# A change to a kernel

A Trainium2 kernel in Tile. Each change is traced through the code before it is run; then its result is given, and at the end why.

## The inputs

From the reference program:

~~~python
D_MODEL = 1024
BATCH = 1
SEQ = 512
DEPTH = 2
GRID_W = 64
CTX_LEN = 256
CHUNK = 128
A_GROUPS = 4
A_W = D_MODEL // 2
A_GROUP_DIM = A_W // A_GROUPS
B_HEAD_DIM = 64
B_W = D_MODEL // 2
B_HEADS = B_W // B_HEAD_DIM
WIN_H = 8
WIN_W = 16
MIX_IN = 2 * A_W + 3 * B_W
MIX_OUT = A_W + B_W
CONV_K = 31
CONV_W = D_MODEL
FFN = 4 * D_MODEL
N_EVEN = (DEPTH + 1) // 2
N_ODD = DEPTH // 2
EPS = 1e-6
NEG = -1e30
kernel_name = "hybrid_gmlp_natten_conformer_dit"
_drawn_inputs = setup_inputs
def setup_inputs(seed: int = 0) -> dict:
    key = jax.random.key(seed)
    ks = jax.random.split(key, 24)
    f32 = jnp.float32
    nrm = lambda k, shape, s: jax.random.normal(k, shape, f32) * s
    D = D_MODEL
    return {
        "x": nrm(ks[0], (BATCH, SEQ, D), 1.0),
        "c": nrm(ks[1], (BATCH, D), 1.0),
        "ctx": nrm(ks[2], (BATCH, CTX_LEN, D), 1.0),
        "c_ctx": nrm(ks[3], (D,), 1.0),
        "w_mod": nrm(ks[4], (DEPTH, D, 6 * D), 0.5 * D ** -0.5),
        "b_mod": nrm(ks[5], (DEPTH, 6 * D), 0.02),
        "norm_g": 1.0 + nrm(ks[6], (DEPTH, 2, D), 0.05),
        "w_in": nrm(ks[7], (N_EVEN, D, MIX_IN), D ** -0.5),
        "w_out": nrm(ks[8], (N_EVEN, MIX_OUT, D), MIX_OUT ** -0.5),
        "ln_v_g": 1.0 + nrm(ks[9], (N_EVEN, A_W), 0.05),
        "w_sp": nrm(ks[10], (N_EVEN, A_GROUPS, CHUNK, CHUNK), CHUNK ** -0.5),
        "b_sp": 1.0 + nrm(ks[11], (N_EVEN, A_GROUPS, CHUNK), 0.1),
        "rpb": nrm(ks[12], (N_EVEN, B_HEADS, 2 * WIN_H - 1, 2 * WIN_W - 1), 0.1),
        "w_pw1": nrm(ks[13], (N_ODD, D, 2 * CONV_W), D ** -0.5),
        "b_pw1": nrm(ks[14], (N_ODD, 2 * CONV_W), 0.02),
        "w_dw": nrm(ks[15], (N_ODD, CONV_K, CONV_W), CONV_K ** -0.5),
        "b_dw": nrm(ks[16], (N_ODD, CONV_W), 0.02),
        "ln_c_g": 1.0 + nrm(ks[17], (N_ODD, CONV_W), 0.05),
        "ln_c_b": nrm(ks[18], (N_ODD, CONV_W), 0.02),
        "w_pw2": nrm(ks[19], (N_ODD, CONV_W, D), CONV_W ** -0.5),
        "b_pw2": nrm(ks[20], (N_ODD, D), 0.02),
        "w_ff1": nrm(ks[21], (DEPTH, D, FFN), D ** -0.5),
        "w_ff2": nrm(ks[22], (DEPTH, FFN, D), FFN ** -0.5),
        "final_g": 1.0 + nrm(ks[23], (D,), 0.05),
    }
def setup_inputs(seed=0):
    import zlib
    import numpy as np
    out = dict(_drawn_inputs(seed))
    spreads = {}
    factors = {'ctx': 129.424,
     'ln_v_g': 7.194,
     'b_sp': 3.472,
     'rpb': 52.464,
     'b_pw1': 8.0,
     'b_dw': 8.0,
     'ln_c_g': 6.062,
     'ln_c_b': 28.23,
     'b_pw2': 8.0,
     'c_ctx': 8.0}
    for name, (base, spread) in spreads.items():
        noise = np.random.default_rng([zlib.crc32(name.encode()), seed]).standard_normal(out[name].shape)
        drawn = base * np.exp(spread * noise) if base else spread * noise
        out[name] = __import__('jax').numpy.asarray(drawn.astype(out[name].dtype))
    for name, factor in factors.items():
        out[name] = (out[name] * factor).astype(out[name].dtype)
    return out
~~~

## The kernel

This version passes the check below. Parts that the changes do not touch are left out, as marked.

~~~python
import math
from collections import deque
from contextlib import ExitStack
import numpy as np
import concourse.bass as bass
import concourse.tile as tile
from concourse import mybir
from concourse._compat import with_exitstack
F32 = mybir.dt.float32
F32R = mybir.dt.float32r
AF = mybir.ActivationFunctionType
ALU = mybir.AluOpType
AX = mybir.AxisListType
P = 128
D = 1024
KC = D // P
T = 512
TC = 256
H = T // 2
EPS = 1e-6
NEG = -1e30
CONV_K = 31
PAD = CONV_K // 2
VECTOR_CONV = (1, 2, 3)
V_BMOD = 0
V_NG = V_BMOD + 96
V_FG = V_NG + 32
V_LNV = V_FG + 8
V_BPW1 = V_LNV + 4
V_WDW = V_BPW1 + 16
V_BDW = V_WDW + 8 * CONV_K
V_LCG = V_BDW + 8
V_LCB = V_LCG + 8
V_BPW2 = V_LCB + 8
NV = V_BPW2 + 8
C_ID = 0
C_ANTI = C_ID + P
C_HEAD = C_ANTI + P
C_TAP = C_HEAD + 2
C_MASK = C_TAP + 32
NC_ = C_MASK + 3 * 256
KSTART = [0, 8, 24, 32]
KKIND = [0, 1, 1, 2]
SHIFT = [0, -8, -8, -16]
@with_exitstack
def body(ctx: ExitStack, tc: tile.TileContext, I: dict, out: bass.AP):
# ... lines 47 to 49 left out
    cp = ctx.enter_context(tc.tile_pool(name="consts", bufs=1))
    wp = ctx.enter_context(tc.tile_pool(name="weights", bufs=1))
    bp = ctx.enter_context(tc.tile_pool(name="blocks", bufs=1))
    pp = ctx.enter_context(tc.tile_pool(name="psum", bufs=8, space=bass.MemoryType.PSUM))
    uid = [0]
    def nm(s):
        uid[0] += 1
        return f"{s}_{uid[0]}"
    def bank():
        return pp.tile([P, 512], F32, tag="ps", name=nm("ps"))
    def blk(dt=F32, s="b"):
        return bp.tile([P, 512], dt, tag="blk", name=nm(s), bufs=18)
    def slot(dt=F32, cols=512, s="t"):
        return bp.tile([P, cols], dt, tag="tmp", name=nm(s), bufs=6)
    def small(cols=8, s="sm"):
        return bp.tile([P, cols], F32, tag="small", name=nm(s), bufs=24)
    FULL = [(0, T)]
    HALVES = [(0, H), (H, T)]
    def mm3(ps, w, a, first, last):
        pe.matmul(ps, w[0], a[0], start=first, stop=False)
        pe.matmul(ps, w[1], a[0], start=False, stop=False)
        pe.matmul(ps, w[0], a[1], start=False, stop=last)
    def split(hi, lo, src, e=None, el=None):
        (e or act.copy)(hi, src)
        (el or dve).tensor_tensor(lo, src, hi.bitcast(F32), op=ALU.subtract)
    class Pieces:
        def __init__(self, parts):
            self.parts = parts
        def __getitem__(self, at):
            _, k, c = at
            return self.parts[k // 2][:, k % 2, c]
    class Weights:
        def __init__(self, srcs):
            self.srcs = srcs
            self.raws, self.his, self.extra = {}, {}, {}
            self.loaded = self.cut = self.used = self.freed = 0
        def load(self):
            n = self.loaded
            if n >= len(self.srcs):
                return
            self.loaded += 1
            t = wp.tile([P, KC, 256], F32, tag="raw", name=nm("raw"), bufs=2)
            sync.dma_start(t, self.srcs[n].rearrange("p (k c) -> p k c", c=256))
            self.raws[n] = t
        def piece(self, i, q, el=None):
            if q == 0:
                if i in self.extra:
                    parts = self.extra[i]()
                else:
                    hl = [wp.tile([P, KC, 256], F32R, tag=t, name=nm(t), bufs=2) for t in ("whi", "wlo")]
                    parts = [[t[:, 2 * j : 2 * j + 2, :] for j in range(4)] for t in hl]
                self.his[i] = tuple(Pieces(t) for t in parts)
            hi, lo = self.his[i]
            e = (dve, pool)[q % 2] if el == "both" else el
            split(hi.parts[q], lo.parts[q], self.raws[i][:, 2 * q : 2 * q + 2, :], el=e)
            self.cut += 1
            if q == 3:
                del self.raws[i]
                self.load()
        def pieces(self, n=1, el=None):
            for _ in range(n):
                i, q = divmod(self.cut, 4)
                held = sum(t not in self.extra for t in range(self.freed, i))
                if i >= self.loaded or (held > 1 and i not in self.extra):
                    return
                self.piece(i, q, el)
        def use(self):
            i = self.used
            self.used += 1
            while self.cut < 4 * (i + 1):
                before = self.cut
                self.pieces()
                assert self.cut > before
            return self.his.pop(i)
        def free(self):
            self.freed += 1
    ff_srcs = []
    for l in range(2):
        s = [I["w_ff1"][l, i] for i in range(4)]
        for g in range(1, 4):
            f1 = [I["w_ff1"][l, 4 * g + i] for i in range(4)]
            f2 = [I["w_ff2"][l, g - 1, i] for i in range(4)]
            s += [f1[0]] + (f2 + f1[1:] if g < 3 else f2[:3] + f1[1:] + f2[3:])
        ff_srcs.append(s + [I["w_ff2"][l, 3, i] for i in range(4)])
    w_in = I["w_in"]
    W = Weights([w_in[i] for i in (4, 5, 8, 9, 6, 7, 2, 3, 0, 1)] + [I["w_out"][i] for i in range(4)]
                + ff_srcs[0] + [I["w_pw1"][i] for i in range(8)] + [I["w_pw2"][i] for i in range(4)]
                + ff_srcs[1])
    aux = deque()
    def work(us):
        while aux and us > 0:
            queue = aux[0]
            cost, go = queue.popleft()
            go()
            us -= cost
            if not queue:
                aux.popleft()
            elif len(aux) > 1:
                aux[0], aux[1] = aux[1], aux[0]
    def steps(m, w, c, acts, evac, t0=0, t1=T, ks=range(KC), every=2):
        ks = list(ks)
        ps = bank()[:, : t1 - t0]
        for n, k in enumerate(ks):
            mm3(ps, (w[0][:, k, c : c + P], w[1][:, k, c : c + P]),
                (acts[k][0][:, t0:t1], acts[k][1][:, t0:t1]), n == 0, n == len(ks) - 1)
            if n % every == every - 1 and n < len(ks) - 1:
                yield
        evac(m, ps, t0, t1)
        yield
    def run(gen):
        for _ in gen:
            pass
    def together(ms, acts, evac, t0=0, t1=T, ks=range(KC), hook=None):
        ks = list(ks)
        pss = [bank()[:, : t1 - t0] for _ in ms]
        for n, k in enumerate(ks):
            a = acts[k][0][:, t0:t1], acts[k][1][:, t0:t1]
            for (m, w, c), ps in zip(ms, pss):
                pe.matmul(ps, w[0][:, k, c : c + P], a[0], start=n == 0, stop=False)
                pe.matmul(ps, w[1][:, k, c : c + P], a[0], start=False, stop=False)
            for (m, w, c), ps in zip(ms, pss):
                pe.matmul(ps, w[0][:, k, c : c + P], a[1], start=False, stop=n == len(ks) - 1)
            if hook:
                hook(n)
        return [lambda m=m, ps=ps: evac(m, ps, t0, t1) for (m, w, c), ps in zip(ms, pss)]
    def chunk(m, w, c, acts, evac, us, ks=range(KC), t0=0, t1=T, np_=2, el=None):
        ks = list(ks)
        ps = bank()[:, : t1 - t0]
        for n, k in enumerate(ks):
            mm3(ps, (w[0][:, k, c : c + P], w[1][:, k, c : c + P]),
                (acts[k][0][:, t0:t1], acts[k][1][:, t0:t1]), n == 0, n == len(ks) - 1)
        W.pieces(np_, el)
        work(us)
        evac(m, ps, t0, t1)
    ma = ExitStack()
    mpa = ma.enter_context(tc.tile_pool(name="mixer_a", bufs=1))
    def aslot(dt=F32, s="a"):
        return mpa.tile([P, 512], dt, tag="ablk", name=nm(s), bufs=12)
    cc = slot(cols=KC * 32, s="cc").rearrange("p (k m) -> p k m", m=32)
    sync.dma_start(cc, I["cc"])
    x0 = []
    for k in range(KC):
        t = aslot(s="x0")
        x0.append(t)
        sync.dma_start(t, I["xT"][:, k, :])
    st = ExitStack()
    sp = st.enter_context(tc.tile_pool(name="start", bufs=1))
    wmA = []
    def graw():
        return wp.tile([P, 2048], F32, tag="graw", name=nm("graw"), bufs=1)
    def load_wmA(i):
        w = graw() if i == 0 else sp.tile([P, 2048], F32, name=f"wmA{i}")
        sync.dma_start(w, I["wmA"][i])
        wmA.append(w.rearrange("p (k n) -> p k n", k=2))
    vec = cp.tile([P, NV], F32, name="vec")
    sync.dma_start(vec, I["vec"])
    kon = cp.tile([P, NC_], F32, name="kon")
    sync.dma_start(kon[:, :C_MASK], I["kon"][:, :C_MASK])
    for i in range(4):
        load_wmA(i)
    W.load()
    W.load()
    for i in range(4, 8):
        load_wmA(i)
    ctile = []
    for k in range(0, KC, 2):
        t = aslot(s="ctx")
        sync.dma_start(t.rearrange("p (a b) -> p a b", b=TC), I["ctxT"][:, k : k + 2, :])
        ctile += [t[:, :TC], t[:, TC:]]
    sync.dma_start(kon[:, C_MASK:], I["kon"][:, C_MASK:])
    ident = kon[:, C_ID : C_ID + P]
    anti = kon[:, C_ANTI : C_ANTI + P]
    ones = cp.tile([P, P], F32, name="ones")
    pool.memset(ones, 1.0)
    epsc = cp.tile([P, 1], F32, name="epsc")
    pool.memset(epsc, EPS)
    expo = cp.tile([P, 2], F32, name="expo")
    pool.memset(expo, -0.5)
    eps4 = cp.tile([P, 1], F32, name="eps4")
    pool.memset(eps4, 4 * EPS)
    def vcol(base, i, n=1):
        return vec[:, base + i : base + i + n]
    def preload(func):
        act.activation(small(1, "pre"), epsc, func)
    mods = {}
    class SumSq:
        def __init__(self, e=None):
            self.acc = self.late = None
            self.e = e or dve
        def add(self, src, t0, t1):
            if self.acc is None:
                self.acc = blk(s="acc")
                self.done = 0
            if self.done < t1:
                assert self.done == t0
                self.done = t1
                act.activation(self.acc[:, t0:t1], src, AF.Square)
                return
            sq = slot(cols=t1 - t0, s="sq")
            act.activation(sq, src, AF.Square)
            self.flush()
            self.late = sq, t0, t1
        def flush(self):
            if self.late:
                sq, t0, t1 = self.late
                self.e.tensor_tensor(self.acc[:, t0:t1], self.acc[:, t0:t1], sq, op=ALU.add)
                self.late = None
        def total(self, t0, t1):
            self.flush()
            self.ps = bank()[:, : t1 - t0]
            pe.matmul(self.ps, ones, self.acc[:, t0:t1], start=True, stop=True)
        def rstd(self, t0, t1):
            r = slot(cols=t1 - t0, s="rstd")
            act.activation(r, self.ps, AF.Sqrt, bias=epsc, scale=1.0 / D)
            dve.reciprocal(r, r)
            return r
    def gain(norm, s):
        t = small(8, "gs")
        dve.scalar_tensor_tensor(t, s, 1.0, vcol(V_NG, norm * 8, 8), op0=ALU.add, op1=ALU.mult)
        return t
    def modulate(items, r, alt):
        low = None
        for k, (src, gs, sh, hi, lo) in enumerate(items):
            t = slot(cols=src.shape[-1], s="t")
            dve.scalar_tensor_tensor(t, src, gs, r, op0=ALU.mult, op1=ALU.mult)
            if alt(k):
                act.activation(t, t, AF.Identity, bias=sh)
                act.copy(hi, t)
            else:
                act.activation(hi, t, AF.Identity, bias=sh)
            if low:
                low()
            def low(t=t, sh=sh, hi=hi, lo=lo, k=k):
                if alt(k):
                    pool.tensor_tensor(lo, t, hi.bitcast(F32), op=ALU.subtract)
                else:
                    dve.scalar_tensor_tensor(lo, t, sh, hi.bitcast(F32), op0=ALU.add, op1=ALU.subtract)
            yield
        low()
        yield
    def pair(s="h"):
        return blk(F32R, s + "hi"), blk(F32R, s + "lo")
    sc = blk(s="sc")[:, : KC * 32].rearrange("p (k m) -> p k m", m=32)
    act.activation(sc, cc, AF.Silu)
# ... lines 294 to 300 left out
    def mod_products(f, k0, k1):
        if k0 == 0:
            pmod[f] = bank()[:, :256]
        for k in range(k0, k1):
            for g in range(4):
                pe.matmul(pmod[f][32 * g : 32 * g + 32, :], sc[:, k, :],
                          wmA[4 * f + k // 2][:, k % 2, g * 256 : (g + 1) * 256],
                          start=k == 0, stop=k == KC - 1)
    def mod_columns(f):
        pm = pmod[f]
        ms = slot(cols=256, s="ms")
        act.copy(ms, pm)
        pmt = bank()[:, :256]
        for j in range(2):
            pe.transpose(pmt[:, j * P : (j + 1) * P], ms[:, j * P : (j + 1) * P], ident)
        m = cp.tile([P, 2, 2, 4], F32, name=f"modA{f}")
        gs = cp.tile([P, 2, 4], F32, name=f"gsA{f}")
# ... lines 318 to 326 left out
    def colA(v, k):
        f, j = divmod(k, 4)
        return gsA[f][:, v, j : j + 1], modA[f][:, v, 0, j : j + 1]
    h = [pair() for _ in range(KC)]
    q0 = [bank() for _ in range(4)]
    def first_products(k0, k1):
        for k in range(k0, k1):
            for n in range(4):
                w, c = wqk[n // 2], (n % 2) * P
                mm3(q0[n], (w[0][:, k, c : c + P], w[1][:, k, c : c + P]), h[k], k == 0, k == KC - 1)
    def first_operand(f):
        return modulate([(x0[k], *colA(0, k), h[k][0], h[k][1]) for k in range(4 * f, 4 * f + 4)], r0,
                        lambda k: False)
    cB = cp.tile([P, D], F32, name="cB")
    for i in range(2):
        pb = bank()
        for k in range(4):
            dgc = slot(cols=P, s="dgc")
            pool.tensor_scalar(dgc, ident, sc[:, 4 * i + k, 0:1], None, op0=ALU.mult)
            pe.matmul(pb[:, k * P : (k + 1) * P], ones, dgc, start=True, stop=True)
        act.copy(cB[:, i * 512 : (i + 1) * 512], pb)
    mod_products(0, 0, 8)
    mod_columns(0)
# ... lines 350 to 358 left out
    W.piece(1, 2)
    run(mod)
    W.piece(0, 3, pool)
    W.piece(1, 3)
# ... lines 363 to 371 left out
    for k in range(KC):
        cs.add(ctile[k], 0, TC)
    run(first_operand(1))
    st.close()
    first_products(4, 5)
# ... lines 377 to 380 left out
    for l, q in gemv_srcs:
        mods[(l, q)] = cp.tile([P, 8], F32, name=f"mod{l}{q}")
    gemv_tile = {}
    gpool = [None, 1]
    gs_ = ExitStack()
    def gemv_load(i):
        if i < 40:
            if gpool[0] and i % 2:
                t = gpool[0].tile([P, 2048], F32, tag="graw2", name=nm("graw2"), bufs=1)
            else:
                t = graw()
            sync.dma_start(t, I["wmB"][i])
            gemv_tile[i] = t
    def gemv(j):
        i, e = divmod(j, 2)
        l, q = gemv_srcs[j // 8]
        wv = gemv_tile[i][:, e * D : (e + 1) * D]
        dve.tensor_tensor_reduce(
            out=wv, in0=wv, in1=cB, scale=1.0, scalar=vcol(V_BMOD, l * 48 + q * 8 + j % 8),
            op0=ALU.mult, op1=ALU.add, accum_out=mods[(l, q)][:, j % 8 : j % 8 + 1])
        if e:
            del gemv_tile[i]
            while gpool[1] < (i + 3 if gpool[0] else i + 2):
                gemv_load(gpool[1])
                gpool[1] += 1
    def queue_gemv(j0, j1):
        jobs = [(1.2, lambda j=j: gemv(j)) for j in range(j0, j1)]
        if aux:
            aux[0].extend(jobs)
        else:
            aux.append(deque(jobs))
    mix = ExitStack()
    mp = mix.enter_context(tc.tile_pool(name="mixer", bufs=1))
    def mslot(dt=F32, s="m"):
        return mp.tile([P, 512], dt, tag="mblk", name=nm(s), bufs=14)
    def perm(t):
        return t.rearrange("p (b r c) -> p r b c", b=8, r=8)
    def tok(t):
        return t.rearrange("p (r b c) -> p r b c", b=8, r=8)
# ... lines 420 to 435 left out
    def first_v():
        ts = [mp.tile([P, 512], F32R, tag="s", name=nm("w3"), bufs=4) for _ in range(4)]
        lo = wp.tile([P, 2048], F32R, tag="graw", name=nm("w3"), bufs=1)
        return [[t.rearrange("p (k c) -> p k c", c=256) for t in
                 (ts if e == 0 else [lo[:, 512 * q : 512 * q + 512] for q in range(4)])] for e in range(2)]
# ... lines 441 to 450 left out
    def ctx_k(p_, w, c):
        ps = bank()[:, :TC]
        for k in range(KC):
            mm3(ps, (w[0][:, k, c : c + P], w[1][:, k, c : c + P]), hc[k], k == 0, k == KC - 1)
            if k == 3:
                yield
        t = mslot(F32R, "kc")
        act.copy(t[:, :TC], ps)
        dve.tensor_tensor(t[:, TC:], ps, t[:, :TC].bitcast(F32), op=ALU.subtract)
        kc_s[p_] = (t[:, :TC], t[:, TC:])
        yield
    def turn_v(m, t):
        v = mp.tile([P, 7, P], F32, tag="vtok", name=nm("vtok"), bufs=2)
        pa, pb = bank(), bank()
        for i in range(4):
            pe.transpose(pa[:, i * P : (i + 1) * P], t[:, i * P : (i + 1) * P], ident)
        for i in range(3):
            pe.transpose(pb[:, i * P : (i + 1) * P], t[:, i * P + 64 : (i + 1) * P + 64], ident)
        act.copy(v[:, 0:4, :].rearrange("p a b -> p (a b)"), pa)
        act.copy(v[:, 4:7, :].rearrange("p a b -> p (a b)"), pb[:, : 3 * P])
        v_s[m] = v
    later = deque()
    def evac_v(m, ps, t0, t1):
        t = aslot(s="vt")
        act.copy(perm(t), tok(ps))
        later.append(lambda: turn_v(m, t))
    def do_later():
        while later:
            later.popleft()()
    vc = [mp.tile([P, 512], F32, tag="vc", name=f"vc{i}", bufs=2) for i in range(2)]
    def ctx_v(i, w, n):
        ps = bank()[:, :256]
        for k in range(KC):
            hh, hl = hc[k][0][:, n * P : (n + 1) * P], hc[k][1][:, n * P : (n + 1) * P]
            pe.matmul(ps, hh, w[0][:, k, :], start=k == 0, stop=False)
            pe.matmul(ps, hl, w[0][:, k, :], start=False, stop=False)
            pe.matmul(ps, hh, w[1][:, k, :], start=False, stop=k == KC - 1)
            if k == 3:
                yield
        act.copy(vc[n][:, i * 256 : (i + 1) * 256], ps)
        yield
    def values(i):
        w = W.use()
        for e in range(2):
            yield from steps(2 * i + e, w, e * P, h, evac_v)
        yield from ctx_v(i, w, 0)
        yield from ctx_v(i, w, 1)
        W.free()
        if i == 0:
            do_later()
    def project(p_):
        w = W.use()
        yield from steps(("q", p_), w, 0, h, evac_qk)
        yield from steps(("k", p_), w, P, h, evac_qk)
        yield from ctx_k(p_, w, P)
        W.free()
    biases = mp.tile([P, 13, 256], F32, name="biases")
    pool.memset(biases[:, 12, :], 0.0)
    def load_bias(hd):
        rev = mp.tile([P, 272], F32, tag="rev", name=nm("rev"), bufs=2)
        src = I["rpb"]
        for b in range(2):
            sync.dma_start(
                rev[64 * b : 64 * b + 64, :265],
                bass.AP(src.tensor, src.offset + hd * 465 + 8 * b, [[31, 8], [1, 8], [1, 265]]))
        return rev
    def head_bias(hd, rev):
        ps = bank()
        pe.matmul(ps[:, :265], anti, rev[:, :265], start=True, stop=True)
        bt = biases[:, 3 * (hd % 4) : 3 * (hd % 4) + 3, :]
        for kind, sh in enumerate((0, -8, -16)):
# ... lines 522 to 530 left out
    gmv = mp.tile([P, 4, 4, 2], F32, name="gmv")
    gn, u_s = {}, {}
    def gelu2(dst, ps, n):
        t = slot(cols=n, s="gelu")
        act.activation(t, ps, AF.Square, scale=math.sqrt(0.044715))
        dve.scalar_tensor_tensor(t, t, 1.0, ps, op0=ALU.add, op1=ALU.mult)
        act.activation(t, t, AF.Tanh, scale=math.sqrt(2.0 / math.pi))
        dve.scalar_tensor_tensor(dst, t, 1.0, ps, op0=ALU.add, op1=ALU.mult)
    def gate(i):
        w = W.use()
        for n in range(4):
            ps = bank()[:, :256]
            for k in range(KC):
                hh, hl = h[k][0][:, n * P : (n + 1) * P], h[k][1][:, n * P : (n + 1) * P]
                pe.matmul(ps, hh, w[0][:, k, :], start=k == 0, stop=False)
                pe.matmul(ps, hl, w[0][:, k, :], start=False, stop=False)
                pe.matmul(ps, hh, w[1][:, k, :], start=False, stop=k == KC - 1)
                if k == 3:
                    yield
            if i == 0:
                gn[n] = mslot(s="gn")
            gt = gn[n][:, i * 256 : (i + 1) * 256]
            gelu2(gt, ps, 256)
            for e in range(2):
                bs = small(6, "bs")
                dve.bn_stats(bs, gt[:, e * P : (e + 1) * P])
                dve.bn_aggr(gmv[:, n, 2 * i + e, :], bs)
            yield
        W.free()
    def gate_norm():
        sd = mp.tile([P, 16], F32, name="gsd")
        act.activation(sd, gmv[:, :, :, 1].rearrange("p a b -> p (a b)"), AF.Sqrt, bias=eps4)
        dve.reciprocal(sd, sd)
        for n in range(4):
            for g in range(4):
                dve.tensor_scalar(gn[n][:, g * P : (g + 1) * P], gn[n][:, g * P : (g + 1) * P],
                                  gmv[:, n, g, 0:1], sd[:, 4 * n + g : 4 * n + g + 1],
                                  op0=ALU.subtract, op1=ALU.mult)
    def evac_u(m, ps, t0, t1):
        u_s[m] = mslot(s="u")
        gelu2(u_s[m], ps, T)
    def content(i):
        w = W.use()
        for e in range(2):
            yield from steps(2 * i + e, w, e * P, h, evac_u)
        W.free()
    units = [(p_, j) for p_ in range(4) for j in range(4)]
    sm, pts, po, yb, tot = {}, {}, {}, {}, {}
    def scores(u):
        p_, j = units[u]
        b0 = KSTART[j] // 8
        if j == 0:
            tot[p_] = mp.tile([P, 8], F32, tag="tot", name=nm("tot"), bufs=2)
        kk = tuple(k_s[p_][i][:, b0 * 64 : b0 * 64 + 256] for i in range(2))
        pss = []
        for e in range(2):
            hd = 2 * p_ + e
            ps = bank()
            qh = tuple(q_s[hd][i][:, j * P : (j + 1) * P] for i in range(2))
            mm3(ps[:, :256], qh, kk, True, True)
            mm3(ps[:, 256:], qh, kc_s[p_], True, True)
            pss.append(ps)
        res = []
        for e in range(2):
            hd = 2 * p_ + e
            s = mp.tile([P, 512], F32, tag="s", name=nm("s"), bufs=4)
# ... lines 597 to 605 left out
    def turn(u):
# ... lines 607 to 610 left out
        for e in range(2):
# ... lines 612 to 615 left out
            t = mp.tile([P, 512], F32, tag="pt", name=nm("pt"), bufs=2)
            (dve.tensor_copy if e else act.copy)(t, pt)
            pts[u].append(t)
        del sm[u]
    def weigh(u):
# ... lines 621 to 623 left out
        b0 = KSTART[j] // 8
        i0 = b0 // 2 if b0 % 2 == 0 else 4 + b0 // 2
        for i in range(4):
            for e in range(2):
                hd = 2 * p_ + e
                lv = v_s[p_][:, i0 + i, e * 64 : e * 64 + 64] if i < 2 else vc[i - 2][:, hd * 64 : hd * 64 + 64]
                pe.matmul(po[p_][e * 64 : e * 64 + 64, j * P : (j + 1) * P], lv,
                          pts[u][e][:, i * P : (i + 1) * P], start=i == 0, stop=i == 3)
        del pts[u]
        if j == 3:
            pr = bank()
            for i in range(4):
                for e in range(2):
                    pe.matmul(pr[64 * e : 64 * e + 64, i * P : (i + 1) * P],
                              tot[p_][:, 4 * e + i : 4 * e + i + 1].to_broadcast([P, 64]), ident,
                              start=True, stop=True)
            rs = slot(s="rs")
            act.copy(rs, pr)
            b = aslot(s="yb")
            dve.tensor_tensor(tok(b), perm(po[p_]), perm(rs), op=ALU.mult)
            yb[p_] = b
    revs = {hd: load_bias(hd) for hd in range(2)}
    run(ctx_k(0, wqk[0], P))
    W.free()
    run(ctx_k(1, wqk[1], P))
    W.free()
    for n, _ in enumerate(values(0)):
# ... lines 651 to 656 left out
    def filling():
        yield from values(1)
        yield from project(2)
        yield from project(3)
        for name, s in (("bsp", I["b_sp"].partition_broadcast(P)), ("wsp", I["w_spT"])):
            gate_in[name] = mslot(s=name).rearrange("p (g q) -> p g q", q=P)
            sync.dma_start(gate_in[name], s)
        yield from gate(0)
        yield from gate(1)
        yield from content(0)
        yield from content(1)
    fill = filling()
    nfill = [0]
    def more(n):
        for _ in range(n):
            if next(fill, 1) is None:
                nfill[0] += 1
            W.pieces(1)
    NU = len(units)
    for u in range(NU):
# ... lines 677 to 682 left out
        if u >= 1:
            turn(u - 1)
        if p_ < 3 and j in (0, 1):
            revs[2 * p_ + 2 + j] = load_bias(2 * p_ + 2 + j)
        if p_ < 3 and j in (1, 2):
            head_bias(2 * p_ + 1 + j, revs.pop(2 * p_ + 1 + j))
        more(1)
        work(2 if u < 12 else 0)
        if u in (7, 11):
            later.popleft()()
        if u >= 8:
            more(1)
    weigh(NU - 2)
    turn(NU - 1)
    more(2)
    weigh(NU - 1)
    gate_norm()
    more(100)
    y = {}
    for p_ in range(4):
        y[4 + p_] = pair(s="y")
        split(y[4 + p_][0], y[4 + p_][1], yb[p_])
    for g in range(4):
        ps = bank()
        for n in range(4):
            pe.matmul(ps[:, n * P : (n + 1) * P], gn[n][:, g * P : (g + 1) * P], gate_in["wsp"][:, g, :],
                      start=True, stop=True)
        s = slot(s="sg")
        dve.scalar_tensor_tensor(
            s.rearrange("p (n q) -> p n q", q=P), ps.rearrange("p (n q) -> p n q", q=P),
            vcol(V_LNV, g), gate_in["bsp"][:, g : g + 1, :].to_broadcast([P, 4, P]), op0=ALU.mult, op1=ALU.add)
        dve.scalar_tensor_tensor(s, s, 0.5, u_s[g], op0=ALU.mult, op1=ALU.mult)
        y[g] = pair(s="y")
        split(y[g][0], y[g][1], s)
    mix.close()
    ma.close()
    xp = ctx.enter_context(tc.tile_pool(name="stream", bufs=1))
    x = xp.tile([P, KC, T], F32, name="x")
    for i in range(2):
        sync.dma_start(x[:, 4 * i : 4 * i + 4, :], I["xT"][:, 4 * i : 4 * i + 4, :])
    def residual(gate, ss):
        def evac(m, ps, t0, t1):
            dve.scalar_tensor_tensor(x[:, m, t0:t1], ps, gate[:, m : m + 1], x[:, m, t0:t1],
                                     op0=ALU.mult, op1=ALU.add)
            if ss is not None:
                ss.add(x[:, m, t0:t1], t0, t1)
        return evac
    def norm_between(acts, evac, ss, norm, l, qs, qc, evac_next, ids, third, ks=range(KC),
                     between=lambda: None):
        (a0, a1), (b0, b1) = HALVES
        hs = [pair() for _ in range(KC)]
        W.extra[W.used + 2] = third
        w = W.use()
        for i in range(2):
            chunk(4 + i, w, i * P, acts, evac, 0, ks, np_=4, el="both")
        W.free()
        gs = gain(norm, mods[(l, qc)])
        sh = mods[(l, qs)]
        w = W.use()
        def halves(t0, t1, r):
            return modulate([(x[:, k, t0:t1], gs[:, k : k + 1], sh[:, k : k + 1],
                              hs[k][0][:, t0:t1], hs[k][1][:, t0:t1]) for k in range(KC)], r,
                            lambda k: k % 2 == 1)
        def go(gen, n=1):
            for _ in range(n):
                next(gen, None)
        chunk(6, w, 0, acts, evac, 0, ks, a0, a1, 3, "both")
        seven = together([(7, w, P)], acts, evac, a0, a1, ks)[0]
        seven()
        W.pieces(1, pool)
        box = {}
        def hook(n):
            if n == 4:
                ss.total(a0, a1)
                box["a"] = halves(a0, a1, ss.rstd(a0, a1))
        six = together([(6, w, 0)], acts, evac, b0, b1, ks, hook)[0]
        ma_ = box["a"]
        six()
        go(ma_, 2)
        seven = together([(7, w, P)], acts, evac, b0, b1, ks)[0]
        W.free()
        go(ma_, 2)
        seven()
        between()
        go(ma_)
        v0 = W.use()
        v1 = W.use()
        four = [(m, v, c) for m, v, c in zip(ids, (v0, v0, v1, v1), (0, P, 0, P))]
        def hook(n):
            if n == 2:
                ss.total(b0, b1)
                box["b"] = halves(b0, b1, ss.rstd(b0, b1))
            go(ma_)
            if n > 3:
                go(box["b"])
        ea = together(four, hs, evac_next, a0, a1, hook=hook)
        def hook(n):
            if n < 4:
                ea[n]()
            go(box["b"])
            if n > 3:
                W.pieces(1, "both")
        eb = together(four, hs, evac_next, b0, b1, hook=hook)
        W.free()
        W.free()
        for e in eb:
            e()
            W.pieces(1)
        return hs
    preload(AF.Sqrt)
    ss = SumSq()
    order = [4, 5, 6, 7, 0, 1, 2, 3]
    res = residual(mods[(0, 2)], ss)
    w = W.use()
    evs = together([(0, w, 0), (1, w, P)], y, res, ks=order)
    W.free()
    for e in evs:
        e()
    w = W.use()
    for i in range(2):
        chunk(2 + i, w, i * P, y, res, 0, order, el="both")
    W.free()
    def mlp(l, lead, us, tail):
        ff = ExitStack()
        if not l:
            gpool[0] = gs_.enter_context(tc.tile_pool(name="graw2", bufs=1))
        fp = ff.enter_context(tc.tile_pool(name=f"hidden{l}", bufs=1))
        ss = SumSq()
        hid = {}
        def evac1(m, ps, t0, t1):
            if m not in hid:
                hid[m] = tuple(fp.tile([P, T], F32R, tag="hid", name=nm("hid"), bufs=32) for _ in range(2))
            hi, lo = hid[m][0][:, t0:t1], hid[m][1][:, t0:t1]
            z = slot(cols=t1 - t0, s="z")
            act.activation(z, ps, AF.Relu)
            dve.tensor_tensor(z, z, z, op=ALU.mult)
            split(hi, lo, z)
        def third():
            ts = [[fp.tile([P, T], F32R, tag="hid", name=nm("w3"), bufs=32) for _ in range(2)] for _ in range(4)]
            return [[t[e].rearrange("p (k c) -> p k c", c=256) for t in ts] for e in range(2)]
        h = lead(evac1, [(0, i) for i in range(4)], third)
        def ff1(g, i):
            w = W.use()
            for e in range(2):
                chunk((g, 2 * i + e), w, e * P, h, evac1, us)
            W.free()
        def ff2(g, i):
            acts = [hid[(g, k)] for k in range(KC)]
            w = W.use()
            ev = residual(mods[(l, 5)], ss if g == 3 else None)
            for e in range(2):
                chunk(2 * i + e, w, e * P, acts, ev, us)
            W.free()
        ff1(0, 2)
        ff1(0, 3)
        for g in range(1, 4):
            ff1(g, 0)
            n2 = 4 if g < 3 else 3
            for i in range(n2):
                ff2(g - 1, i)
            for i in range(1, 4):
                ff1(g, i)
            for i in range(n2, 4):
                ff2(g - 1, i)
        for i in range(2):
            ff2(3, i)
        r = tail([hid[(3, k)] for k in range(KC)], residual(mods[(l, 5)], ss), ss, ff, third)
        return r
    queue_gemv(24, 80)
    TP = T + 2 * PAD + 1
    cv = {}
    def conv_begin():
        conv = ExitStack()
        vp = conv.enter_context(tc.tile_pool(name="conv", bufs=1))
        cv["stack"], cv["vp"] = conv, vp
        wq = vp.tile([P, KC, 32], F32, name="wq")
        sync.dma_start(wq, I["w_taps"])
        cv["wq"] = wq
        cv["matrices"] = {}
        cv["y"], cv["g"], cv["y4"] = {}, {}, {}
        preload(AF.Sigmoid)
    def evac_glu(m, ps, t0, t1):
        kind, c = m
        if kind == "g":
            sg = slot(cols=t1 - t0, s="sg")
            act.activation(sg, ps, AF.Sigmoid, bias=vcol(V_BPW1, 8 + c))
            cv["g"][c, t0] = sg
            return
        vp = cv["vp"]
        if c not in cv["y"]:
            yt = vp.tile([P, TP], F32, tag="ypad", name=nm("ypad"), bufs=6)
# ... lines 874 to 881 left out
        z = vp.tile([P, T], F32, name=nm("zc"), tag="zc", bufs=8)
        zs[c] = z
        if c in VECTOR_CONV:
            def tap(k):
                if k == 0:
                    dve.tensor_scalar(z, yt[:, 0:T], vcol(V_WDW, c * CONV_K), vcol(V_BDW, c),
                                      op0=ALU.mult, op1=ALU.add)
                else:
                    dve.scalar_tensor_tensor(z, yt[:, k : k + T], vcol(V_WDW, c * CONV_K + k), z,
                                             op0=ALU.mult, op1=ALU.add)
            jobs = [(0.7, lambda k=k: tap(k)) for k in range(CONV_K)]
            aux.append(deque(jobs + [(1.8, lambda: take(c, dve))]))
        else:
            for g in range(4):
                y4 = vp.tile([P, T + 28], F32, tag="y4", name=nm("y4"), bufs=12)
                for u in range(4):
                    to, of = y4[32 * u : 32 * u + 32], yt[32 * g : 32 * g + 32, u : u + T + 28]
                    if c == 7 and g == 3:
                        act.copy(to, of)
                    else:
                        sync.dma_start(to, of)
                cv["y4"][c, g] = y4
    zs = {}
    def conv_weights(c):
        n = len(cv["matrices"]) % 2
        wd = cv["matrices"][c] = cv["wd"][:, n * 1024 : n * 1024 + 1024].rearrange("p (a b) -> p a b", b=32)
        pool.tensor_tensor(
            wd, kon[:, C_TAP : C_TAP + 32].unsqueeze(1).to_broadcast([P, 32, 32]),
            cv["wq"][:, c].unsqueeze(2).to_broadcast([P, 32, 32]), op=ALU.mult)
    def conv_steps(c, t0, t1):
        wd = cv["matrices"][c]
        ps = bank()[:, : t1 - t0]
        for k in range(8):
            if k == 3:
                yield
            for g in range(4):
                pe.matmul(ps[32 * g : 32 * g + 32, :], wd[:, g * 8 + k, :],
                          cv["y4"][c, g][:, 4 * k + t0 : 4 * k + t1], start=k == 0, stop=k == 7)
        act.activation(zs[c][:, t0:t1], ps, AF.Identity, bias=vcol(V_BDW, c))
        yield
    def conv_pe(c, t0=0, t1=T):
        run(conv_steps(c, t0, t1))
    def colsum(ps, t):
        pe.matmul(ps, ones, t, start=True, stop=True)
    def take(c, e, t0=0, t1=T):
        m0 = cv["m0"]
        lsum, lsq = cv["sums", e is pool]
        z = zs[c][:, t0:t1]
        e.tensor_tensor(z, z, m0[:, t0:t1], op=ALU.subtract)
        if (e is pool) not in cv["begun"]:
            cv["begun"].add(e is pool)
            e.tensor_copy(lsum[:, t0:t1], z)
            act.activation(lsq[:, t0:t1], z, AF.Square)
        else:
            sq = slot(cols=t1 - t0, s="sq")
            act.activation(sq, z, AF.Square)
            e.tensor_tensor(lsum[:, t0:t1], lsum[:, t0:t1], z, op=ALU.add)
            e.tensor_tensor(lsq[:, t0:t1], lsq[:, t0:t1], sq, op=ALU.add)
    def conv_module(h):
        vp = cv["vp"]
        cv["sums", False] = tuple(vp.tile([P, T], F32, name=nm("lsum")) for _ in range(2))
        cv["sums", True] = cB[:, :T], cB[:, T:]
        cv["begun"] = set()
        (a0, a1), (b0, b1) = HALVES
        def glu(c):
            w = W.use()
            chunk(("g", c), w, 0, h, evac_glu, 4.0, el=pool)
            chunk(("a", c), w, P, h, evac_glu, 4.0, el=pool)
            W.free()
# ... lines 951 to 955 left out
        def biased(ms):
            for m in ms:
                act.activation(x[:, m, :], x[:, m, :], AF.Identity, bias=bg[:, m : m + 1])
# ... lines 959 to 965 left out
        cv["m0"] = vp.tile([P, T], F32, name="m0")
        ps = bank()
# ... lines 968 to 987 left out
        for i in range(2):
            dve.tensor_tensor(cv["sums", False][i], cv["sums", False][i], cv["sums", True][i], op=ALU.add)
        lsum, lsq = cv["sums", False]
        ch = [pair(s="ch") for _ in range(KC)]
        stat = {}
        def sums(t0, t1):
            ps = bank()[:, :4]
            for i in range(4):
                b = t0 + i % 2 * P
                pe.matmul(ps[:, i : i + 1], (lsum, lsq)[i // 2][:, b : b + P], ones[:, :1], start=True, stop=True)
            q = small(8, "q")
            dve.tensor_scalar(q[:, 0:4], ps, 1.0 / D, None, op0=ALU.mult)
            dve.tensor_tensor(q[:, 4:6], q[:, 0:2], q[:, 0:2], op=ALU.mult)
            dve.scalar_tensor_tensor(q[:, 4:6], q[:, 2:4], EPS, q[:, 4:6], op0=ALU.add, op1=ALU.subtract)
            pool.tensor_tensor(q[:, 2:4], q[:, 4:6], expo, op=ALU.pow)
            stat[t0] = q
        def stats(t0, t1):
            q = stat[t0]
            ps = bank()
            for i in range(4):
                pe.matmul(ps[:, i * P : (i + 1) * P], q[:, i : i + 1].to_broadcast([P, P]), ident,
                          start=True, stop=True)
            r = vp.tile([P, T], F32, tag="mur", name=nm("mur"), bufs=2)
            act.copy(r[:, :H], ps[:, :H])
            act.copy(r[:, H:], ps[:, H:])
            stat[t0] = r
        def normed(t0, t1):
            mu, r = stat[t0][:, :H], stat[t0][:, H:]
            for i in range(KC + 2):
                if i < KC:
                    z = zs[i][:, t0:t1]
                    (pool if i % 2 else dve).tensor_tensor(z, z, mu, op=ALU.subtract)
                if 0 < i < KC + 1:
                    z = zs[i - 1][:, t0:t1]
                    dve.tensor_tensor(z, z, r, op=ALU.mult)
                if i > 1:
                    k = i - 2
                    split(ch[k][0][:, t0:t1], ch[k][1][:, t0:t1], zs[k][:, t0:t1], el=pool if k % 2 else dve)
                if 0 < i < KC + 1:
                    act.activation(z, z, AF.Silu, scale=vcol(V_LCG, i - 1), bias=vcol(V_LCB, i - 1))
                yield
        def go(gen, n=1):
            for _ in range(n):
                next(gen, None)
        take(6, dve, a0, a1)
        conv_pe(7, a0, a1)
# ... lines 1034 to 1039 left out
        na = normed(a0, a1)
        go(na)
        next(last)
        go(na, 2)
        take(6, dve, b0, b1)
        go(na)
        take(7, dve, b0, b1)
        ss = SumSq()
        g1 = mods[(1, 2)]
        evac = residual(g1, ss)
        w0, w1 = W.use(), W.use()
        def hook(n):
            go(na)
            if n == 2:
                sums(b0, b1)
            if n == 4:
                stats(b0, b1)
                cv["nb"] = normed(b0, b1)
            if n > 4:
                go(cv["nb"])
        four = [(0, w0, 0), (1, w0, P), (2, w1, 0), (3, w1, P)]
        evA = together(four, ch, evac, a0, a1, hook=hook)
        nb = cv["nb"]
        for k in range(4):
            evA[k]()
            go(nb)
        go(nb, 9)
        preload(AF.Sqrt)
        evB = together(four, ch, evac, b0, b1, hook=lambda n: W.pieces(1) if n > 5 else None)
        W.free()
        W.free()
        W.pieces(2)
        for e in evB:
            e()
        cv["stack"].close()
        gs_.close()
        return ch, evac, ss
    def lead0(evac, ids, third):
        return norm_between(y, res, ss, 1, 0, 3, 4, evac, ids, third, order)
    def tail0(acts, ev, ss, ff, third):
        while aux:
            work(1)
        def free_gemv():
            ts = [wp.tile([P, 2048], F32R, tag="graw", name=nm("w3"), bufs=1),
                  gpool[0].tile([P, 2048], F32R, tag="graw2", name=nm("w3"), bufs=1)]
            return [[t[:, 512 * q : 512 * q + 512].rearrange("p (k c) -> p k c", c=256) for q in range(4)]
                    for t in ts]
        def between():
            ff.close()
            conv_begin()
        return norm_between(acts, ev, ss, 2, 1, 0, 1, evac_glu, [("g", 0), ("a", 0), ("g", 1), ("a", 1)],
                            free_gemv, between=between)
    h = mlp(0, lead0, 1.2, tail0)
    ch, ev, ssc = conv_module(h)
    def lead1(evac, ids, third):
        return norm_between(ch, ev, ssc, 3, 1, 3, 4, evac, ids, third)
    def tail1(acts, ev, ss, ff, third):
        w = W.use()
        for i in range(2):
            chunk(4 + i, w, i * P, acts, ev, 0)
        W.free()
        w = W.use()
        for t0, t1 in HALVES:
            evs = together([(6, w, 0), (7, w, P)], acts, ev, t0, t1)
            for e in evs:
                e()
            ss.total(t0, t1)
            r = ss.rstd(t0, t1)
            o = wp.tile([P, KC, H], F32, tag="raw", name=nm("o"), bufs=2)
            for k in range(KC):
                dve.scalar_tensor_tensor(o[:, k, :], x[:, k, t0:t1], vcol(V_FG, k), r, op0=ALU.mult, op1=ALU.mult)
                if k % 4 == 3:
                    sync.dma_start(out[:, k - 3 : k + 1, t0:t1], o[:, k - 3 : k + 1, :])
        ff.close()
    mlp(1, lead1, 0, tail1)
def _layout(inp):
    g = {k: np.asarray(v) for k, v in inp.items()}
    f = np.float32
    def cols(v):
        return v.reshape(-1, P).T
    def wt(w):
        k, n = w.shape
        return w.reshape(k // P, P, n // 256, 256).transpose(2, 1, 0, 3).reshape(n // 256, P, (k // P) * 256)
    a = {}
    a["xT"] = g["x"][0].reshape(T, KC, P).transpose(2, 1, 0)
    a["ctxT"] = g["ctx"][0].reshape(TC, KC, P).transpose(2, 1, 0)
    cc = np.zeros((P, KC, 32), f)
    cc[:, :, 0] = cols(g["c"][0])
    cc[:, :, 1] = cols(g["c_ctx"])
    a["cc"] = cc
    wm = g["w_mod"]
    a["wmA"] = wm[0][:, :2048].reshape(4, 2, P, 2, 2, 512).transpose(4, 0, 2, 1, 3, 5).reshape(8, P, 2048)
    rest = np.concatenate([wm[0][:, 2048:].T, wm[1].T], 0)
    a["wmB"] = rest.reshape(40, 2, P, D).transpose(0, 2, 1, 3).reshape(40, P, 2 * D)
    vec = [cols(g["b_mod"]), cols(g["norm_g"]), cols(g["final_g"]), cols(g["ln_v_g"]), cols(g["b_pw1"]),
           g["w_dw"][0].reshape(CONV_K, KC, P).transpose(2, 1, 0).reshape(P, KC * CONV_K),
           cols(g["b_dw"]), cols(g["ln_c_g"]), cols(g["ln_c_b"]), cols(g["b_pw2"])]
    a["vec"] = np.concatenate(vec, 1)
    kon = np.zeros((P, NC_), f)
# ... lines 1139 to 1141 left out
    for kind, sh in enumerate((0, -8, -16)):
        key = np.arange(256)
        wrel = sh + (key // 64) * 8 + key % 8
        lo = c - 8
        if kind == 0:
            lo = np.maximum(lo, 0)
        if kind == 2:
            lo = np.minimum(lo, 0)
        ok = (wrel[None, :] >= lo[:, None]) & (wrel[None, :] < lo[:, None] + 16)
        kon[:, C_MASK + kind * 256 : C_MASK + (kind + 1) * 256] = np.where(ok, 0.0, NEG)
    kon[:64, C_HEAD] = 0.125
    kon[64:, C_HEAD + 1] = 0.125
    kon[:, C_TAP : C_TAP + 32] = np.tile(np.eye(32), (4, 1))
# ... lines 1155 to 1171 left out
def kernel(**inputs):
    import concourse.bacc as _bacc
    from concourse.bass_utils import run_bass_kernel_spmd as _run
    nc = _bacc.Bacc("TRN2", target_bir_lowering=False, num_devices=1)
    arrays, args = {}, {}
    for name, a in _layout(inputs).items():
        arrays[f"in_{name}_dram"] = a
        args[name] = nc.dram_tensor(f"in_{name}_dram", a.shape, mybir.dt.from_np(a.dtype), kind="ExternalInput").ap()
    out = nc.dram_tensor("out_0_dram", (P, KC, T), F32, kind="ExternalOutput").ap()
# ... lines 1181 to 1186 left out
~~~

## The check

Each version is built for the chip and then run in the instruction-level simulator with its race detector on. The run must end, and the outputs must be finite and agree with the reference within bounds. A version can fail by a data race, a semaphore race, a deadlock, NaN or inf, wrong values, a read of memory that it has not written, or a refusal by the build. The simulator fills memory that was never written with NaN and refuses most reads of bytes that still belong to an earlier tile. Tile gives a tile its slot at its first write; tiles of one tag take their slots in the order in which the code first writes them, while other ready work may be reordered; a deadlock over slots is found when the kernel is built. The race detector takes semaphore waits and drains, with what follows from them, as order. Queue order serves between TensorE's matmuls and transposes, except in the row-tile case below; on another engine it does not order a compute instruction's write after an earlier compute instruction's read, whatever the distance. It also counts as data races, when nothing orders them, two engines on one PSUM bank and 32-partition quadrant, reads included; two matmuls from different row tiles of one tiling mode into one bank and quadrant; and two Pool instructions in which different Q7 cores both read or both write the same 16 partitions, the cores being counted from each operand's start partition. A wait on an engine's compute instruction covers its earlier compute instructions. Most reads of SBUF or PSUM bytes last written under another tensor's name are refused, padding included.

## Change 1, to the kernel above

~~~diff
--- before.py
+++ after.py
@@ -154,10 +154,10 @@
                 (acts[k][0][:, t0:t1], acts[k][1][:, t0:t1]), n == 0, n == len(ks) - 1)
             if n % every == every - 1 and n < len(ks) - 1:
                 yield
-        evac(m, ps, t0, t1)
+        run(evac(m, ps, t0, t1))
         yield
     def run(gen):
-        for _ in gen:
+        for _ in gen or ():
             pass
     def together(ms, acts, evac, t0=0, t1=T, ks=range(KC), hook=None):
         ks = list(ks)
@@ -180,7 +180,7 @@
                 (acts[k][0][:, t0:t1], acts[k][1][:, t0:t1]), n == 0, n == len(ks) - 1)
         W.pieces(np_, el)
         work(us)
-        evac(m, ps, t0, t1)
+        run(evac(m, ps, t0, t1))
     ma = ExitStack()
     mpa = ma.enter_context(tc.tile_pool(name="mixer_a", bufs=1))
     def aslot(dt=F32, s="a"):
@@ -728,7 +728,7 @@
                 ss.add(x[:, m, t0:t1], t0, t1)
         return evac
     def norm_between(acts, evac, ss, norm, l, qs, qc, evac_next, ids, third, ks=range(KC),
-                     between=lambda: None):
+                     between=lambda: None, staged=True):
         (a0, a1), (b0, b1) = HALVES
         hs = [pair() for _ in range(KC)]
         W.extra[W.used + 2] = third
@@ -776,8 +776,14 @@
             if n > 3:
                 go(box["b"])
         ea = together(four, hs, evac_next, a0, a1, hook=hook)
+        parts = []
         def hook(n):
-            if n < 4:
+            if n < 4 and staged:
+                if n == 0:
+                    parts.extend(e() for e in ea)
+                for e in parts:
+                    go(e)
+            elif n < 4:
                 ea[n]()
             go(box["b"])
             if n > 3:
@@ -786,7 +792,7 @@
         W.free()
         W.free()
         for e in eb:
-            e()
+            run(e())
             W.pieces(1)
         return hs
     preload(AF.Sqrt)
@@ -808,15 +814,24 @@
             gpool[0] = gs_.enter_context(tc.tile_pool(name="graw2", bufs=1))
         fp = ff.enter_context(tc.tile_pool(name=f"hidden{l}", bufs=1))
         ss = SumSq()
-        hid = {}
+        hid, zbuf = {}, {}
         def evac1(m, ps, t0, t1):
             if m not in hid:
                 hid[m] = tuple(fp.tile([P, T], F32R, tag="hid", name=nm("hid"), bufs=32) for _ in range(2))
             hi, lo = hid[m][0][:, t0:t1], hid[m][1][:, t0:t1]
-            z = slot(cols=t1 - t0, s="z")
+            if t1 - t0 < T:
+                if (m[1] % 2, t0) not in zbuf:
+                    zbuf[m[1] % 2, t0] = fp.tile([P, T], F32, tag="hid", name=nm("z"), bufs=32)
+                z = zbuf[m[1] % 2, t0][:, m[1] // 2 * H : m[1] // 2 * H + H]
+            else:
+                z = slot(s="z")
             act.activation(z, ps, AF.Relu)
+            yield
             dve.tensor_tensor(z, z, z, op=ALU.mult)
-            split(hi, lo, z)
+            yield
+            act.copy(hi, z)
+            yield
+            dve.tensor_tensor(lo, z, hi.bitcast(F32), op=ALU.subtract)
         def third():
             ts = [[fp.tile([P, T], F32R, tag="hid", name=nm("w3"), bufs=32) for _ in range(2)] for _ in range(4)]
             return [[t[e].rearrange("p (k c) -> p k c", c=256) for t in ts] for e in range(2)]
@@ -1088,7 +1103,7 @@
             ff.close()
             conv_begin()
         return norm_between(acts, ev, ss, 2, 1, 0, 1, evac_glu, [("g", 0), ("a", 0), ("g", 1), ("a", 1)],
-                            free_gemv, between=between)
+                            free_gemv, between=between, staged=False)
     h = mlp(0, lead0, 1.2, tail0)
     ch, ev, ssc = conv_module(h)
     def lead1(evac, ids, third):
~~~

### Trace

1. Hunks in order.
 - `steps` and `chunk`: the evacuation call becomes `run(evac(...))`.
 - `run`: iterates `gen or ()`.
 - `norm_between`: gains `staged=True`.
 - Second-half hook: with `staged`, four generators are made at n = 0 and each is advanced once for n = 0..3. The later `eb` loop becomes `run(e())`.
 - `mlp`: gains `zbuf`. `evac1` becomes a generator with three yields. On half-width calls its `z` is a 256-column slice of a `[P, T]` F32 tile of tag `hid` (bufs=32) instead of a `tmp` slot.
 - `tail0`: passes `staged=False`.

2. Is some evacuation created but never executed? A generator function does nothing until advanced, so every caller of `evac1` matters.
 - It reaches `chunk` from `ff1`, where `run` exhausts it.
 - It reaches `norm_between` as `evac_next` through `lead0` and `lead1`. There `ea` goes through the staged hook and `eb` through `run(e())`.
 - The other callers of `together` that call the lambdas bare are the `seven` and `six` lines, the `evs` loops, and `evA`/`evB`. They carry `residual`, an ordinary function, so a bare call still emits it.

 No printed path drops an `evac1`.

3. Does `run` break on ordinary evacuations? `residual`, `evac_u`, `evac_v` and the printed branch of `evac_glu` return None, and `None or ()` is an empty loop. A generator object is truthy, so it is iterated. `evac_qk` and part of `evac_glu` are left out. The parts shown give no reason for them to return an iterable.

4. Stage count, by hand, for one generator of `ea`:
 - n = 0: `act.activation(z, ps, AF.Relu)`, then yield.
 - n = 1: the square, then yield.
 - n = 2: `act.copy(hi, z)`, then yield.
 - n = 3: the `lo` subtract, then the end of the body. `go` uses `next(gen, None)`, so StopIteration is absorbed.

 Four advances cover four stages exactly. `together` calls the hook for n = 0..7 since `ks` is `range(KC)`, so n = 3 is reached. At n = 4..7 the branch is skipped, as `elif n < 4` is false. For the tail, `staged=False` takes `ea[n]()` and `evac_glu` is emitted as before. Each lambda binds m and ps as defaults, so the generators hold distinct banks.

5. Do the z slices overlap? In the lead, `ids` is (0,0)..(0,3).
 - At t0 = 0: m = 0 gives tile (0,0) columns 0:256; m = 1 gives tile (1,0) 0:256; m = 2 gives tile (0,0) 256:512; m = 3 gives tile (1,0) 256:512.
 - At t0 = 256, tiles (0,256) and (1,256) are used in the same way.

 All eight slices are disjoint and inside 512 columns. Each is written whole by Relu before the square, the copy and the subtract read it under the same name, so no unwritten byte is read. `zbuf` is made per `mlp` call, so the second layer does not touch the closed pool of the first. The full-width branch keeps `slot(s="z")`, whose default of 512 columns equals T.

6. Can tag `hid` run out of its 32 slots? First writes in code order, within one layer:
 - The `third` tiles, 8 of them (weight index `W.used + 2`, taken as `v0`), are cut before the `four` products: 8.
 - Two z tiles at n = 0: 10. Four `hi` at n = 2 and four `lo` at n = 3: 18.
 - Two z tiles in the `eb` loop: 20. `hi` and `lo` already exist there, since `hid[m]` is set.
 - `ff1(0,2)` and `ff1(0,3)`: 8 more, 28.
 - `ff1(1,0)`: 4 more, 32.

 The next new tiles are those of `ff1(1,1..3)`, 12 of them. By then the 8 weight tiles had their last read in `eb`'s matmuls and the 4 z tiles in the subtracts of `ea` and `eb`, two in each, all earlier in the code. That frees 12 slots.

 Were slots taken in strict rotation, tiles 32..43 would land on slots 0..11. Slots 10 and 11 hold group-0 tiles, whose last readers are `ff2(0,0..3)`, written before `ff1(1,1)`. So no wait points forward in either case.

7. Later groups: g = 2 needs 16 slots after all of `ff2(0,·)`, with group 1 holding 16. For g = 3, `ff1(3,0)` follows all of `ff2(1,·)`, and `ff2(2,3)` comes after `ff1(3,3)` with groups 2 and 3 holding 16 + 16 = 32. That fits, provided the z tiles are gone, and step 6 showed that their last access is in the lead. The tail takes no `hid` tile: `tail0` uses `free_gemv` and `tail1` registers no extra weights. The tag's footprint stays at 32 × 2048 bytes, as the new tiles have the same shape and 4-byte elements.

8. PSUM: `ea` holds four banks while `eb` writes four at its first k, eight in all of `bufs=8`. The sum-of-squares bank for the second half was read by `rstd` inside the preceding `together`; the `six` and `seven` banks were evacuated before it. All four Relu now come at n = 0 rather than one per trip, so `ea`'s banks are released earlier. Each Relu reads a bank PE is no longer writing, since `eb` uses other tiles and a live tile has its own bank. The Trainium skill on PSUM counts concurrent access as a collision per bank and quadrant; here the banks differ, and the matmul-to-Relu wait is a tile dependency.

9. Could the new interleaving make ACT or Vector wait in a circle? After n = 0, ACT has the four Relu followed by `modulate`'s item 4. The Relu need only `ea`'s matmuls, which precede every `eb` matmul on PE. `eb` at k = 4 needs `hs[4]` of the second half: item 4 is emitted at n = 0 and its `low` at n = 1, before that matmul. The Vector squares at n = 1 need only the Relu. Pressure on `tmp` (6 slots) falls: the half-width z leave it, and `modulate` keeps about two t alive plus one rstd. The order is consistent.

10. Ordering between engines: Relu (ACT) to square (Vector) to copy (ACT) to subtract (Vector) crosses engines at each stage. The in-place square is followed by an ACT read. The Trainium skill says a Vector drain does not make such data visible without a semaphore; the builder derives these waits from the tile accesses, and spreading the trace over hooks does not hide any access. Operands are SBUF F32/F32R at partition 0 except Relu's one PSUM source, so Vector inputs share a start quadrant. Values equal those of `split`.

11. Weighing: no fault followed from any step. The riskiest new access is the z tile borrowed from the full `hid` tag. It closes through `zbuf` being used only under `if t1 - t0 < T`, so its readers end in the lead before the 33rd tile is needed. The forecast is that the version builds, runs to the end and agrees with the reference.

Verdict before the run: it passes the check (chance of passing: 94 in 100).

### Result

The version passed the check.

## Why change 1 passed

A near version deadlocked:

~~~text
DeadlockException: Deadlock detected!
Tile raw_591_3319 (needed by I-3320, InstDMACopy from kernel.py::92) is waiting for a slot of tag 'raw' of pool 'weights' (bufs=2); all of that tag's slots are held by raw_535_2862, raw_544_2938.
Tile t_586_3214 (needed by I-3215, InstTensorScalarPtr from kernel.py::274) is waiting for a slot of tag 'tmp' of pool 'blocks' (bufs=6); all of that tag's slots are held by rstd_563_3076, t_585_3194, z_575_3180, z_578_3184, z_581_3188, z_584_3192.
If the tiles on a line above must be live at the same time, raise bufs= for their tag or give some of them another tag.
  line 1191, in kernel: with tile.TileContext(nc) as tc:
~~~

From that version to this one:

~~~diff
--- before.py
+++ after.py
@@ -815,10 +815,15 @@
         fp = ff.enter_context(tc.tile_pool(name=f"hidden{l}", bufs=1))
         ss = SumSq()
-        hid = {}
+        hid, zbuf = {}, {}
         def evac1(m, ps, t0, t1):
             if m not in hid:
                 hid[m] = tuple(fp.tile([P, T], F32R, tag="hid", name=nm("hid"), bufs=32) for _ in range(2))
             hi, lo = hid[m][0][:, t0:t1], hid[m][1][:, t0:t1]
-            z = slot(cols=t1 - t0, s="z")
+            if t1 - t0 < T:
+                if (m[1] % 2, t0) not in zbuf:
+                    zbuf[m[1] % 2, t0] = fp.tile([P, T], F32, tag="hid", name=nm("z"), bufs=32)
+                z = zbuf[m[1] % 2, t0][:, m[1] // 2 * H : m[1] // 2 * H + H]
+            else:
+                z = slot(s="z")
             act.activation(z, ps, AF.Relu)
             yield
~~~

The change keeps four z values alive over several hook calls. They are written by the Relus at n = 0 and last read by `dve.tensor_tensor(lo, z, hi.bitcast(F32), op=ALU.subtract)` at n = 3. Between those trips `go(box["b"])` runs `modulate`, which takes a `t` from tag `tmp`, bufs=6.

The near version took z from `slot`. Its message lists the six holders: one `rstd`, `t_585` and z_575, z_578, z_581, z_584. `t_586` is the next `modulate` item, taken at n = 1. None of the six can be freed first. The z tiles have their subtract at n = 3, `rstd` is read by the later items, and `t_585` is last read by `low()`; these reads are Vector instructions written after the `t_586` instruction, also on Vector, and `tc.manual_schedule()`, in the lines left out, keeps Vector's instructions in the order written. The `raw_591` line is likely a consequence.

This version puts the half-width z in `fp.tile([P, T], F32, tag="hid", ...)`, so `tmp` holds `rstd` and about two `t`.

The loan from `hid` fits. Weights, z and `hi`/`lo` come to 8 + 4 + 8 = 20 tiles, then 8 and 4 make 32. The next 12 come in `ff1(1,1..3)`, after the last reads of the 8 weight tiles and the 4 z.

On a chip. No chip run of this version is shown, and a pass in the simulator leaves that open.

The trace in hindsight. Steps 6 and 9 decide the case together. Step 9 counts `tmp`: the half-width z "leave it", with "about two t alive plus one rstd" left, so `t_586`'s counterpart finds a slot. Step 6 then shows that the borrowed `hid` slots return in time: 20, 28, 32, with 12 freed before 12 are asked for. Recounted, both hold.

The last step names the `hid` loan as the riskiest access; the near version's message shows the sharper risk was `tmp`, which step 9 had closed only briefly. Step 3 leans on the left-out `evac_qk` and part of `evac_glu`; the pass settles that they work under `run`. The pass does not show which of step 6's two slot orders for `hid` the builder uses; by step 6 neither makes a wait point forward.

To carry over. When an evacuation is split into stages interleaved with another generator under `tc.manual_schedule()`, count the slots of every shared tag at each stage: a tile now held until a last stage on one engine must not block a tile that the other generator first writes on that engine in between.
